# A change to a kernel

A Trainium2 kernel in Tile. Each change is traced through the code before it is run; then its result is given, and at the end why.

## The inputs

From the reference program:

~~~python
D_MODEL = 1024
BATCH = 1
SEQ = 512
DEPTH = 1
SSM_GROUP_CH = 16
SSM_WIDTH = D_MODEL // 2
SSM_GROUPS = SSM_WIDTH // SSM_GROUP_CH
SSM_STATE = 64
DT_MIN = 1e-3
DT_MAX = 1e-1
GMLP_WIDTH = D_MODEL // 2
GMLP_HEADS = 8
GMLP_HEAD_DIM = GMLP_WIDTH // GMLP_HEADS
CHUNK = 128
PROJ_WIDTH = SSM_WIDTH + 2 * GMLP_WIDTH + 2 * D_MODEL
N_EXPERTS = 32
TOP_K = 4
D_EXPERT = D_MODEL
SWIGLU_LIMIT = 7.0
SWIGLU_ALPHA = 1.702
ROUTE_BLOCK = 128
N_MOD = 6
EPS = 1e-6
kernel_name = 'hybrid_s5_gmlp_moe_block'
_first_inputs = setup_inputs
_narrow_inputs = setup_inputs
~~~

The reference program's inputs, by name, type and shape:

~~~text
x: float32 [1, 512, 1024]
c: float32 [1, 1024]
ada_w: float32 [1, 1024, 6144]
ada_b: float32 [1, 6144]
norm1_g: float32 [1, 1024]
w_in: float32 [1, 1024, 3584]
ssm_a_re: float32 [1, 32, 64]
ssm_a_im: float32 [1, 32, 64]
ssm_log_dt: float32 [1, 32]
ssm_b_re: float32 [1, 32, 64, 16]
ssm_b_im: float32 [1, 32, 64, 16]
ssm_c_re: float32 [1, 32, 16, 64]
ssm_c_im: float32 [1, 32, 16, 64]
ssm_d: float32 [1, 512]
ssm_glu_w: float32 [1, 512, 512]
ssm_glu_b: float32 [1, 512]
w_branch_a: float32 [1, 512, 1024]
gmlp_ln_g: float32 [1, 512]
gmlp_ln_b: float32 [1, 512]
gmlp_ws: float32 [1, 8, 128, 128]
gmlp_bs: float32 [1, 8, 128]
w_branch_b: float32 [1, 512, 1024]
w_out: float32 [1, 1024, 1024]
norm2_g: float32 [1, 1024]
router_w: float32 [1, 1024, 32]
router_b: float32 [1, 32]
moe_w_in: float32 [1, 32, 1024, 2048]
moe_b_in: float32 [1, 32, 2048]
moe_w_out: float32 [1, 32, 1024, 1024]
moe_b_out: float32 [1, 32, 1024]
final_g: float32 [1024]
~~~

## The kernel

This version passes the check below. Parts that the changes do not touch are left out, as marked.

~~~python
import math
from contextlib import ExitStack, nullcontext
import concourse.bass as bass
import concourse.tile as tile
from concourse import mybir
from concourse.bass import ds
from concourse._compat import with_exitstack
F32 = mybir.dt.float32
F32R = mybir.dt.float32r
BF16 = mybir.dt.bfloat16
I32 = mybir.dt.int32
U32 = mybir.dt.uint32
AF = mybir.ActivationFunctionType
OP = mybir.AluOpType
MAGIC = 12582912.0
TWO_PI_A = 6.28125
TWO_PI_B = 0.0019350051879882812
TWO_PI_C = 2.0 * math.pi - TWO_PI_A - TWO_PI_B
INV_TWO_PI = 1.0 / (2.0 * math.pi)
LN2_A = 0.693359375
LN2_B = math.log(2.0) - LN2_A
EPS = 1e-6
RSQRT_MAGIC = 1597463007.0
S, D = 512, 1024
# ... lines 25 to 28 left out
def dap(src, offset, dims):
    return bass.AP(tensor=src.tensor, offset=src.offset + offset, ap=dims)
@with_exitstack
def tile_hybrid_block(ctx: ExitStack, tc: tile.TileContext, x, c, ada_w, ada_b, norm1_g, w_in,
                      ssm_a_re, ssm_a_im, ssm_log_dt, ssm_b_re, ssm_b_im, ssm_c_re, ssm_c_im,
                      ssm_d, ssm_glu_w, ssm_glu_b, w_branch_a, gmlp_ln_g, gmlp_ln_b, gmlp_ws,
                      gmlp_bs, w_branch_b, w_out, norm2_g, router_w, router_b, moe_w_in,
                      moe_b_in, moe_w_out, moe_b_out, final_g, out, dbg=None, upto=99, nh=20, n_exp=NE, pf=(4, 7, 9, 11)):
    nc = tc.nc
    v, sc, pe, gp = nc.vector, nc.scalar, nc.tensor, nc.gpsimd
    PS = bass.MemoryType.PSUM
    const = ctx.enter_context(tc.tile_pool(name="const", bufs=1))
    big = ctx.enter_context(tc.tile_pool(name="big", bufs=nh))
    dram = ctx.enter_context(tc.tile_pool(name="dram", bufs=1, space=bass.MemoryType.DRAM))
    front = ExitStack()
    sm = front.enter_context(tc.tile_pool(name="sm", bufs=1))
# ... lines 45 to 49 left out
    psm = front.enter_context(tc.tile_pool(name="psm", bufs=4, space=PS))
    def H(shape, dt=F32, name="h"):
        return big.tile(shape, dt, tag="H", name=name)
    def G():
        return psg.tile([128, 512], F32, tag="g", name="g")
    def M():
        return psm.tile([128, 512], F32, tag="m", name="m")
    def dump(name, ap):
        if dbg is not None and name in dbg:
            gp.dma_start(dbg[name], ap)
    jp = sm.tile([128, 128], I32, name="jp")
    gp.iota(jp, pattern=[[1, 128]], base=0, channel_multiplier=-1)
    ident = const.tile([128, 128], F32, name="ident")
    v.tensor_scalar(ident, jp, 0.0, None, op0=OP.is_equal)
    halfpi = const.tile([128, 1], F32, name="halfpi")
    v.memset(halfpi, math.pi / 2)
# ... lines 66 to 82 stand in the diff
        return t
    def ada_load(vec):
        t = []
        for kk in range(4):
            w = H([128, 2, 1024], name="adaw")
            sy.dma_start(w, dap(ada_w, 2 * kk * 128 * 6144 + vec * 1024,
                                [[6144, 128], [128 * 6144, 2], [1, 1024]]))
            t.append(w)
        return t
    def wload(src, width, k0, col):
        w = H([128, 4, 512], name="wraw")
        sy.dma_start(w, dap(src, k0 * 128 * width + col, [[width, 128], [128 * width, 4], [1, 512]]))
        return w
    def wloads(src, width, K, col):
        return [wload(src, width, k0, col) for k0 in range(0, K, 4)]
# ... lines 98 to 117 stand in the diff
            sy.dma_start(cdup[:, a, :, h, :], dap(src, 0, [[64, 128], [8192, 4], [1, 64]]))
    v.tensor_copy(rt[64:80, :].rearrange("p (a b) -> p a b", a=2),
# ... lines 120 to 262 stand in the diff
            for q in range(4):
                pe.matmul(ps[32 * q:32 * q + 32, 0:256], cTr[:, k, :],
                          w[k // 2][:, k % 2, 256 * q:256 * q + 256], start=(k == 0), stop=(k == 7))
        return ps
    def to_cols(row, name):
        ps = M()
        for j in range(2):
            pe.transpose(ps[:, 128 * j:128 * j + 128], row[:, 128 * j:128 * j + 128], ident)
        col = sm.tile([128, 8], F32, name=name)
        v.tensor_copy(col.rearrange("p (q j) -> p q j", j=2),
                      ps[:, 0:256].rearrange("p (j q r) -> p q j r", j=2, q=4)[:, :, :, 0])
        return col
    splits, split_done = [], [0]
    def product(acts, channel_major, evac, raws, lo=gp):
        P = dict(acts=acts, cm=channel_major, evac=evac, ws={}, base=len(splits), n=len(acts) // 2)
        for kp in range(P["n"]):
            splits.append((P, kp, raws[kp // 2][:, 2 * (kp % 2):2 * (kp % 2) + 2, :], lo))
        return P
    def split_to(n):
        for P, kp, raw, lo in splits[split_done[0]:n]:
            whi = wsp.tile([128, 2, 512], F32R, tag="whi", name="whi")
            wlo = wsp.tile([128, 2, 512], F32R, tag="wlo", name="wlo")
            split(whi, wlo, raw, lo)
            P["ws"][kp] = (whi, wlo)
        split_done[0] = max(split_done[0], min(n, len(splits)))
    def block(P, kp, m):
        whi, wlo = P["ws"][kp]
        ms = slice(128 * m, 128 * m + 128)
        for kk in range(2):
            k = 2 * kp + kk
            ahi, alo = P["acts"][k]
            if P["cm"]:
                trips = [(whi[:, kk, ms], ahi), (whi[:, kk, ms], alo), (wlo[:, kk, ms], ahi)]
            else:
                trips = [(ahi[:, ms], whi[:, kk, :]), (alo[:, ms], whi[:, kk, :]), (ahi[:, ms], wlo[:, kk, :])]
            for n, (l, r) in enumerate(trips):
                pe.matmul(P["ps"][m], l, r, start=(k == 0 and n == 0), stop=(k == 2 * P["n"] - 1 and n == 2))
        if kp == P["n"] - 1:
            P["evac"](m, P["ps"][m])
    def step(P, kp, ahead=2, bank=G):
        if kp == 0:
            P["ps"] = [bank() for _ in range(4)]
        split_to(P["base"] + kp + 1 + ahead)
        for m in range(4):
            block(P, kp, m)
# ... lines 308 to 322 stand in the diff
        def xx(a_):
            return a_[:, k0:k0 + 4].unsqueeze(2).to_broadcast([128, 4, 4, 16])
        re, im, p, q = [tmp[:, n].rearrange("p (k t h) -> p k t h", k=4, t=4) for n in range(4)]
        gp.tensor_mul(q, cc(1), xx(xim))
        v.tensor_mul(re, cc(0), xx(xre))
        gp.tensor_mul(p, cc(1), xx(xre))
        v.tensor_mul(im, cc(0), xx(xim))
        v.tensor_sub(re, re, q)
        if neg:
            v.scalar_tensor_tensor(im, im, -1.0, p, op0=OP.mult, op1=OP.subtract)
        else:
            v.tensor_add(im, im, p)
        for d, s_ in ((dre, re), (dim, im)):
# ... lines 336 to 342 stand in the diff
        for a_ in range(2):
            ps = M()
            for j in range(4):
                pe.transpose(ps[:, 128 * j:128 * j + 128], Be[qd][a_][:, j], ident)
            sc.activation(BT[a_][:, 4 * qd:4 * qd + 4].rearrange("p a b -> p (a b)"), ps, AF.Copy)
    def t2(shape=(128, 512), name="t2"):
        return wsp.tile(list(shape), F32, tag="t2", bufs=2, name=name)
    hhi = [H([128, 4, 512], F32R, name="hhi") for _ in range(2)]
    hlo = [H([128, 4, 512], F32R, name="hlo") for _ in range(2)]
    hT = [(hhi[k // 4][:, k % 4, :], hlo[k // 4][:, k % 4, :]) for k in range(8)]
    us = dram.tile([512, 4, 128], F32, name="us")
    zs = dram.tile([128, 16, 128], F32, name="zs")
    def evac_u(m, ps):
        t = wsp.tile([128, 4, 128], F32, tag="t2", bufs=2, name="uT")
# ... lines 357 to 399 stand in the diff
    icb = iota_c.unsqueeze(1).to_broadcast([128, 16, 128])
    gp.tensor_mul(ct, ph.unsqueeze(2).to_broadcast([128, 16, 128]), icb)
    for qd in range(2, 4):
        operators_b(qd)
    v.tensor_scalar(ct, ct, MAGIC, MAGIC, op0=OP.add, op1=OP.subtract)
    for pr in range(16):
# ... lines 406 to 412 stand in the diff
        ps = M()
        for blk in range(4):
            pe.transpose(ps[:, 128 * blk:128 * blk + 128],
                         cdup[:, a, blk].rearrange("p a b -> p (a b)"), ident)
        pv = ps.rearrange("p (k g h) -> p k g h", g=2, h=16)
        for h in range(2):
            sc.activation(csel[64 * h:64 * h + 64, a], pv[64 * h:64 * h + 64, :, h, :], AF.Copy)
    v.tensor_scalar(cneg, csel[:, 1], -1.0, None, op0=OP.mult)
# ... lines 421 to 427 stand in the diff
    U = H([128, 16, 128], name="U")
    for t in range(4):
        sy.dma_start(U[32 * t:32 * t + 32], dap(us, 128 * t, [[512, 32], [32 * 512, 16], [1, 128]]))
    kps = psm.tile([128, 512], F32, tag="m", name="kps")
    for qd in range(4):
        for j in range(4):
            pr = 4 * qd + j
            pe.matmul(kps[:, 16 * pr:16 * pr + 16], Be[qd][0][:, j], csel[:, 0, pr], start=True, stop=False)
            pe.matmul(kps[:, 16 * pr:16 * pr + 16], Be[qd][1][:, j], cneg[:, pr], start=False, stop=True)
    pidx = ssm.tile([128, 4], F32, name="pidx")
    pi = sm.tile([128, 2], I32, name="pi")
    gp.iota(pi[:, 0:1], pattern=[[0, 1]], base=0, channel_multiplier=1)
    v.tensor_scalar(pi[:, 1:2], pi[:, 0:1], 4, 1, op0=OP.arith_shift_right, op1=OP.bitwise_and)
    v.tensor_copy(pidx[:, 1:2], pi[:, 1:2])
    v.tensor_scalar(pidx[:, 0:1], pidx[:, 1:2], -1.0, 1.0, op0=OP.mult, op1=OP.add)
    CC = [H([128, 16, 128], name="CC") for _ in range(2)]
    IM = H([128, 16, 4, 32], name="IM")
    for t in CC + [IM]:
        gp.memset(t, 0.0)
    for qd in range(4):
        qs = slice(4 * qd, 4 * qd + 4)
        expand(CC[0][:, qs], CC[1][:, qs], LC, csel[:, 0], csel[:, 1], ex[qd][:, 0], 4 * qd, True)
    km = H([128, 16, 2, 16], name="km")
    for g in range(2):
        v.tensor_scalar(km[:, :, g], kps[:, 0:256].rearrange("p (k h) -> p k h", h=16),
                        pidx[:, g:g + 1], None, op0=OP.mult)
    v.tensor_mul(kd[96:128], ident[96:128, 96:128].unsqueeze(1).to_broadcast([32, 16, 32]),
                 d_c[96:128].unsqueeze(2).to_broadcast([32, 16, 32]))
    kmv = km.rearrange("p k g h -> p k (g h)")
    v.tensor_add(kmv[96:128], kmv[96:128], kd[96:128])
    for t in range(4):
        sy.dma_start(IM[0:32 * (t + 1), :, t, :], kmv[32 * (3 - t):128])
    step(pgu, 0)
    step(pgu, 1)
    state = {}
    def scan_in(qd):
        k0 = 4 * qd
        vps = []
        for a in range(2):
            ps = M()
            for j in range(4):
                pe.matmul(ps[:, 128 * j:128 * j + 128], BT[a][:, k0 + j], U[:, k0 + j], start=True, stop=True)
            vps.append(ps)
        cq, sq = [a[:, k0:k0 + 4].rearrange("p a b -> p (a b)") for a in (ct, st)]
        wk = H([128, 4, 512], name="wk")
        v.tensor_mul(wk[:, 0], vps[0], cq)
        v.tensor_mul(wk[:, 2], vps[1], sq)
        v.tensor_mul(wk[:, 1], vps[1], cq)
        v.tensor_mul(wk[:, 3], vps[0], sq)
        v.tensor_add(wk[:, 0], wk[:, 0], wk[:, 2])
        v.tensor_sub(wk[:, 1], wk[:, 1], wk[:, 3])
        for a in range(2):
            for j in range(4):
                js = slice(128 * j, 128 * j + 128)
                v.tensor_tensor_scan(wk[:, 2 + a, js], e4[:, k0 + j:k0 + j + 1].to_broadcast([128, 128]),
# ... lines 483 to 495 left out
        state[qd] = ss
    def scan_out(qd):
        k0, ss = 4 * qd, state[qd]
        ps = M()
        for j in range(4):
            o = ps[:, 128 * j:128 * j + 128]
            pe.matmul(o, IM[:, k0 + j].rearrange("p a b -> p (a b)"), U[:, k0 + j], start=True, stop=False)
            pe.matmul(o, CC[0][:, k0 + j], ss[:, 0, j, 0:128], start=False, stop=False)
            pe.matmul(o, CC[1][:, k0 + j], ss[:, 1, j, 0:128], start=False, stop=True)
        zq = U[:, k0:k0 + 4]
        sc.activation(zq.rearrange("p a b -> p (a b)"), ps, AF.Gelu_apprx_tanh)
        nc.scalar.dma_start(zs[:, k0:k0 + 4], zq)
    sig = {}
    def gate(g, half, raws, lo=gp):
        sig[g, half] = t = H([128, 4, 512], name="sig")
        return product(hT, True, lambda m, ps, t=t: sc.activation(t[:, m], ps, AF.Sigmoid), raws, lo)
    scan_in(0)
    step(pgu, 2)
    raw_g = {}
    for g, half in ((0, 0), (0, 1)):
        raw_g[g, half] = wloads(w_in, 3584, 8, 1536 + 1024 * g + 512 * half)
    pg00 = gate(0, 0, raw_g[0, 0])
    pg01 = gate(0, 1, raw_g[0, 1])
    step(pgu, 3)
    scan_in(1)
    scan_out(0)
    step(pgv, 0)
    step(pgv, 1)
    scan_in(2)
    scan_out(1)
    step(pgv, 2)
    step(pgv, 3)
    scan_in(3)
    scan_out(2)
    step(pg00, 0)
    step(pg00, 1)
    scan_out(3)
    step(pg00, 2)
    step(pg00, 3)
    rows4 = dram.tile([4, 1024], F32, name="rows4")
    def ada_row(vec, r, w, col=None):
        rb_ = quarter_rows(ada_b, 1024 * vec)
        ps = ada_vec(vec, w)
        rv = t2(name="rv")[:, 0:256]
        if vec == 4:
            g2_ = quarter_rows(norm2_g, 0)
            v.scalar_tensor_tensor(rv, ps[:, 0:256], 1.0, rb_, op0=OP.add, op1=OP.add)
            v.tensor_mul(rv, rv, g2_)
        else:
            v.tensor_add(rv, ps[:, 0:256], rb_)
        gp.dma_start(dap(rows4, 1024 * r, [[256, 4], [1, 256]]), rv[0:128:32, :])
        return to_cols(rv, col) if col else None
    wsr = H([128, 2, 8, 128], name="wsr")
    sy.dma_start(wsr[:, 0], dap(gmlp_ws, 0, [[128, 128], [128 * 128, 8], [1, 128]]))
    lnr = H([128, 2, 512], name="lnr")
    sy.dma_start(lnr[:, 0], dap(gmlp_ln_g, 0, [[0, 128], [1, 512]]))
    sy.dma_start(lnr[:, 1], dap(gmlp_ln_b, 0, [[0, 128], [1, 512]]))
    ada2 = ada_load(2)
    raw_g[1, 0] = wloads(w_in, 3584, 8, 2560)
    pg10 = gate(1, 0, raw_g[1, 0])
    bst, mv = sm.tile([128, 4, 6], F32, name="bst"), sm.tile([128, 4, 2], F32, name="mv")
    for i in range(4):
        v.bn_stats(bst[:, i], gv[:, i])
    for i in range(4):
        v.bn_aggr(mv[:, i], bst[:, i])
    rstdv = sm.tile([128, 4], F32, name="rstdv")
    rsqrt_of(rstdv, mv[:, :, 1], sm, 4)
    step(pg01, 0)
    gp.affine_select(wsr[:, 0], wsr[:, 0], pattern=[[0, 8], [-1, 128]], compare_op=OP.is_ge, fill=0.0,
                     base=0, channel_multiplier=1)
    for i in range(4):
        v.tensor_scalar(gv[:, i], gv[:, i], mv[:, i, 0:1], rstdv[:, i:i + 1], op0=OP.subtract, op1=OP.mult)
        v.tensor_mul(gv[:, i], gv[:, i], lnr[:, 0])
        v.tensor_add(gv[:, i], gv[:, i], lnr[:, 1])
    step(pg01, 1)
    for hh in range(2):
        ps = M()
        for j in range(4):
            pe.transpose(ps[:, 128 * j:128 * j + 128], wsr[:, 0, 4 * hh + j], ident)
        sc.activation(wsr[:, 1, 4 * hh:4 * hh + 4].rearrange("p a b -> p (a b)"), ps, AF.Copy)
    step(pg01, 2)
    for hh in range(4):
        ps = M()
        for j in range(2):
            hd = 2 * hh + j
            hs = slice(64 * hd, 64 * hd + 64)
            o = ps[:, 256 * j:256 * j + 256].rearrange("p (n c) -> p n c", n=4)
            pe.matmul(o, wsr[:, 1, hd], gv[:, :, hs], start=True, stop=True)
            v.scalar_tensor_tensor(gu[:, :, hs], o, bs_c[:, hd:hd + 1], gu[:, :, hs], op0=OP.add, op1=OP.mult)
    step(pg01, 3)
    ada_row(2, 0, ada2)
    step(pg10, 0)
    umhi, umlo = H([128, 4, 512], F32R, name="umhi"), H([128, 4, 512], F32R, name="umlo")
    for k in range(4):
        ps = M()
        for n in range(4):
            pe.transpose(ps[:, 128 * n:128 * n + 128], gu[:, n, 128 * k:128 * k + 128], ident)
        split(umhi[:, k], umlo[:, k], ps)
    umT = [(umhi[:, k], umlo[:, k]) for k in range(4)]
    raw_g[1, 1] = wloads(w_in, 3584, 8, 3072)
    ada4 = ada_load(4)
    raw_b = [wloads(w_branch_b, 1024, 4, 0)]
    pg11 = gate(1, 1, raw_g[1, 1])
    step(pg10, 1)
    step(pg10, 2)
    raw_b.append(wloads(w_branch_b, 1024, 4, 512))
    def branch_b(half):
        t = sig[1, half]
        return product(umT, True, lambda m, ps: v.tensor_mul(t[:, m], ps, t[:, m]), raw_b[half])
    pb = [branch_b(0)]
    step(pg10, 3)
    g2c = ada_row(4, 1, ada4, "g2c")
    ada3 = ada_load(3)
    raw_glu = wloads(ssm_glu_w, 512, 4, 0)
    zt = H([128, 4, 512], name="zt")
    for pp in range(4):
        sy.dma_start(zt[32 * pp:32 * pp + 32].rearrange("p b (t x) -> p b t x", t=4),
                     dap(zs, 128 * pp, [[2048, 32], [512, 4], [65536, 4], [1, 128]]))
    step(pg11, 0)
    zhi, zlo = H([128, 4, 512], F32R, name="zhi"), H([128, 4, 512], F32R, name="zlo")
    split(zhi, zlo, zt)
    def evac_glu(m, ps):
        t = t2(name="gs")
        sc.activation(t, ps, AF.Sigmoid, bias=glu_bc[:, m:m + 1])
        v.tensor_mul(zt[:, m], t, zt[:, m])
        sc.activation(ahi[:, m], zt[:, m], AF.Copy)
        if low[0]:
            v.tensor_sub(*low[0])
        low[0] = (alo[:, m], zt[:, m], ahi[:, m])
        if m == 3:
            v.tensor_sub(*low[0])
            low[0] = None
    step(pg11, 1)
    step(pg11, 2)
    def evac_a(half):
        def f(m, ps):
            t = sig[0, half][:, m]
            tv = t.rearrange("p (c t) -> p c t", t=4)
            v.tensor_mul(tv, ps.rearrange("p (t c) -> p c t", t=4), tv)
            mm = t2(name="mm")
            v.tensor_add(mm, t, sig[1, half][:, m])
            sc.activation(mhi[half][:, m], mm, AF.Copy)
            if low[0]:
                v.tensor_sub(*low[0])
            low[0] = (mlo[half][:, m], mm, mhi[half][:, m])
            if m == 3:
                v.tensor_sub(*low[0])
                low[0] = None
        return f
    step(pg11, 3)
    sh2c = ada_row(3, 2, ada3, "sh2c")
    pglu = product([(zhi[:, k], zlo[:, k]) for k in range(4)], True, evac_glu, raw_glu)
    pb.append(branch_b(1))
    steps(pb[0])
    raw_a = [wloads(w_branch_a, 1024, 4, 512 * half) for half in range(2)]
    ahi, alo = H([128, 4, 512], F32R, name="ahi"), H([128, 4, 512], F32R, name="alo")
    aT = [(ahi[:, k], alo[:, k]) for k in range(4)]
    pa = [product(aT, True, evac_a(half), raw_a[half], v) for half in range(2)]
    ada5 = ada_load(5)
# ... lines 655 to 657 left out
    for n in range(2):
        for part in range(2):
            rows_ = braw[64 * part:64 * part + 64, n]
            for a in range(2):
                nc.scalar.dma_start(rows_[:, 256 * a:256 * a + 256],
                                    dap(moe_b_in, 16 * 2048 * n + 1024 * a, [[2048, 16], [256, 4], [1, 256]]))
            nc.scalar.dma_start(rows_[:, 512:768], dap(moe_b_out, 16 * 1024 * n, [[256, 64], [1, 256]]))
    bhl = H([128, 2, 768], F32R, name="bhl")
    sc.activation(bhl, braw, AF.Copy)
# ... lines 667 to 669 left out
    si = H([128, 4, 128], I32, name="si")
    sf = H([128, 4, 128], name="sf")
    gp.iota(si[:, 0], pattern=[[1, 4], [0, 32]], base=0, channel_multiplier=0)
    gp.iota(si[:, 1], pattern=[[2, 2], [0, 64]], base=0, channel_multiplier=0)
    gp.iota(si[:, 2], pattern=[[1, 128]], base=0, channel_multiplier=0)
    gp.iota(si[:, 3], pattern=[[0, 128]], base=0, channel_multiplier=1)
# ... lines 676 to 684 left out
    steps(pb[1], 2, M)
# ... lines 686 to 690 left out
    rv = rx[:, 0:1024].rearrange("p (a n e) -> p a n e", n=2, e=32)
# ... lines 692 to 694 left out
    sy.dma_start(rw, dap(router_w, 0, [[32, 128], [128 * 32, 8], [1, 32]]))
    sy.dma_start(rb, dap(router_b, 0, [[0, 1], [1, 32]]))
    v.memset(one_row, 1.0)
    v.memset(zrow, 0.0)
    cps = M()
    for k in range(8):
        pe.matmul(cps[0:1, 0:32], sh2c[:, k:k + 1], rw[:, k], start=(k == 0), stop=(k == 7))
    v.tensor_add(rb, cps[0:1, 0:32], rb)
    v.tensor_mul(rw, rw, g2c.unsqueeze(2).to_broadcast([128, 8, 32]))
    sy.dma_start(dap(acc, S * 1024, [[512, 128], [1, 512]]), zrow)
    mhi = [H([128, 4, 512], F32R, name="mhi") for _ in range(2)]
    mlo = [H([128, 4, 512], F32R, name="mlo") for _ in range(2)]
    mT = [(mhi[k // 4][:, k % 4], mlo[k // 4][:, k % 4]) for k in range(8)]
    ada_row(5, 3, ada5)
    cps = M()
    pe.matmul(cps[:, 0:32], one_row, rb, start=True, stop=True)
    lbias = rx[:, 1920:1952]
    v.tensor_copy(lbias, cps[:, 0:32])
    raw_o = [wloads(w_out, 1024, 8, 0)]
    g1 = H([128, 1024], name="g1")
    sy.dma_start(g1, dap(rows4, 0, [[0, 128], [1, 1024]]))
    def scale_columns(half):
        for t in raw_o[half]:
            gp.tensor_mul(t, t, g1[:, 512 * half:512 * half + 512].unsqueeze(1).to_broadcast([128, 4, 512]))
    scale_columns(0)
    x2 = []
    for i in range(2):
        t = H([128, 2, 1024], name="x2")
        sy.dma_start(t, dap(x, i * 256 * 1024, [[1024, 128], [128 * 1024, 2], [1, 1024]]))
        x2.append(t)
# ... lines 725 to 780 left out
    gp.iota(iota_r, pattern=[[0, 2], [1, 64]], base=0, channel_multiplier=0,
            allow_small_or_imprecise_dtypes=True)
    v.tensor_scalar(rep64, iota_r, ptok, None, op0=OP.is_equal)
    gp.iota(iota_r, pattern=[[0, 4], [1, 32]], base=0, channel_multiplier=0,
            allow_small_or_imprecise_dtypes=True)
# ... lines 786 to 805 left out
        ps = M()
        for k in range(4):
            pe.transpose(ps[:, 128 * k:128 * k + 128], xx[:, 128 * k:128 * k + 128], ident)
        xT = wsp.tile([128, 512], F32, tag="t2", bufs=2, name="xT")
# ... lines 810 to 812 left out
        ps = M()
# ... lines 814 to 818 left out
    def after_out(half, m, ps):
        xx = x2[m // 2][:, m % 2]
        hs = slice(512 * half, 512 * half + 512)
# ... lines 822 to 832 left out
        for _ in range(3):
# ... lines 834 to 931 left out
    rt = ctx.enter_context(tc.tile_pool(name="rt", bufs=1, side="right", reuse_waits="tile"))
# ... lines 933 to 937 left out
    cps = M()
# ... lines 939 to 944 left out
    def tables(t, n, reps, tab, mul, o, ps_, tile_):
        N = len(reps)
        r = tile_("slt")[0:n]
        sc.activation(r, t[0:n, 0:64], AF.Copy)
        ps = ps_()
# ... lines 950 to 952 left out
        iv, em = [tile_(n).rearrange("p (n e) -> p n e", e=32)[:, 0:N] for n in ("iv", "em")]
# ... lines 954 to 958 left out
    def front_tile(n):
        return sm.tile([128, 64], F32, name=n)
# ... lines 961 to 981 left out
        gp.indirect_dma_start(out=dst, out_offset=None, in_=rows_,
                              in_offset=bass.IndirectOffsetOnAxis(ap=idx, axis=0),
                              bounds_check=n * S - 1, oob_is_err=False)
# ... lines 985 to 997 left out
        ps = PT()
# ... lines 999 to 1007 left out
        sc.activation(sg, g, AF.Sigmoid, scale=ALPHA)
# ... lines 1009 to 1015 left out
        p = [pab.tile([128, 512], F32, tag=f"pu{u}", name="pu") for u in range(2)]
# ... lines 1017 to 1051 left out
        gp.indirect_dma_start(out=rows_, out_offset=bass.IndirectOffsetOnAxis(ap=icol, axis=0),
                              in_=y, in_offset=None, compute_op=OP.add)
# ... lines 1054 to 1132 left out
    with tc.manual_schedule(engines={mybir.EngineType.PE}):
# ... lines 1134 to 1151 left out
def kernel(**inputs):
# ... lines 1153 to 1157 left out
    for name in _INS:
        a = np.ascontiguousarray(inputs[name])
        arrays[f"in_{name}"] = a
        args.append(nc.dram_tensor(f"in_{name}", a.shape, mybir.dt.from_np(a.dtype),
                                   kind="ExternalInput").ap())
    args.append(nc.dram_tensor("out", (1, S, D), F32, kind="ExternalOutput").ap())
# ... lines 1164 to 1167 left out
~~~

## The check

Each version is built for the chip and then run in the instruction-level simulator with its race detector on. The run must end, and the outputs must be finite and agree with the reference within bounds. A version can fail by a data race, a semaphore race, a deadlock, NaN or inf, wrong values, a read of memory that it has not written, or a refusal by the build. The simulator fills memory that was never written with NaN and refuses most reads of bytes that still belong to an earlier tile. Tile gives a tile its slot at its first write; tiles of one tag take their slots in the order in which the code first writes them, while other ready work may be reordered; a deadlock over slots is found when the kernel is built. The race detector takes semaphore waits and drains, with what follows from them, as order. Queue order serves between TensorE's matmuls and transposes, except in the row-tile case below; on another engine it does not order a compute instruction's write after an earlier compute instruction's read, whatever the distance. It also counts as data races, when nothing orders them, two engines on one PSUM bank and 32-partition quadrant, reads included; two matmuls from different row tiles of one tiling mode into one bank and quadrant; and two Pool instructions in which different Q7 cores both read or both write the same 16 partitions, the cores being counted from each operand's start partition. A wait on an engine's compute instruction covers its earlier compute instructions. Most reads of SBUF or PSUM bytes last written under another tensor's name are refused, padding included.

## Change 1, to the kernel above

~~~diff
--- before.py
+++ after.py
@@ -66,17 +66,23 @@
     iota_c = sm.tile([128, 128], F32, name="iota_c")
     gp.iota(iota_c, pattern=[[1, 128]], base=0, channel_multiplier=0,
             allow_small_or_imprecise_dtypes=True)
+    ET = mybir.EngineType
+    ordered = tc.manual_schedule(engines={ET.PE, ET.DVE, ET.Activation, ET.Pool})
+    ordered.__enter__()
     sy = nc.sync
     rt, sml = ssm.tile([128, 128], F32, name="rt"), ssm.tile([128, 34], F32, name="sml")
-    cR = sm.tile([8, 128], F32, name="cR")
+    rows = sm.tile([64, 128], F32, name="rows")
     v.memset(rt, 0.0)
+    v.memset(rows, 0.0)
     sy.dma_start(sml[64:80, 0:2], dap(ssm_log_dt, 0, [[2, 16], [1, 2]]))
     sy.dma_start(rt[0:16, :], dap(ssm_a_re, 0, [[128, 16], [1, 128]]))
     sy.dma_start(rt[16:32, :], dap(ssm_a_im, 0, [[128, 16], [1, 128]]))
-    sy.dma_start(cR, dap(c, 0, [[128, 8], [1, 128]]))
+    sy.dma_start(rows[0:8], dap(c, 0, [[128, 8], [1, 128]]))
     gp.dma_start(sml[96:112, 2:34], dap(ssm_d, 0, [[32, 16], [1, 32]]))
-    gp.dma_start(rt[40:44, :], dap(ssm_glu_b, 0, [[128, 4], [1, 128]]))
-    gp.dma_start(rt[44:52, :], dap(gmlp_bs, 0, [[128, 8], [1, 128]]))
+    gp.dma_start(rows[8:24], dap(ada_b, 0, [[128, 16], [1, 128]]))
+    gp.dma_start(rows[24:32], dap(norm1_g, 0, [[128, 8], [1, 128]]))
+    gp.dma_start(rows[32:36], dap(ssm_glu_b, 0, [[128, 4], [1, 128]]))
+    gp.dma_start(rows[36:44], dap(gmlp_bs, 0, [[128, 8], [1, 128]]))
     def quarter_rows(src, offset):
         t = wsp.tile([128, 256], F32, tag="rb", bufs=3, name="rb")
         gp.dma_start(t, dap(src, offset, [[256, 4], [0, 32], [1, 256]]))
@@ -98,20 +104,21 @@
     xt = []
     for i in range(2):
         t = H([128, 2, 1024], name="xt")
-        sy.dma_start(t, dap(x, i * 256 * 1024, [[1024, 128], [128 * 1024, 2], [1, 1024]]))
+        for j in range(2):
+            sy.dma_start(t[:, j], dap(x, (2 * i + j) * 128 * 1024, [[1024, 128], [1, 1024]]))
         xt.append(t)
+    ada_h = {}
+    raw_in = {0: []}
     par = H([128, 8, 16, 16], name="par")
     bre, bim, csel, cneg = par[:, 0], par[:, 1], par[:, 2:4], par[:, 4]
     kd = par[:, 5:7].rearrange("p a b c -> p (a b c)").rearrange("p (a b) -> p a b", a=16)
-    sy.dma_start(bre, dap(ssm_b_re, 0, [[16, 128], [2048, 16], [1, 16]]))
-    sy.dma_start(bim, dap(ssm_b_im, 0, [[16, 128], [2048, 16], [1, 16]]))
-    r_b1 = quarter_rows(ada_b, 1024)
-    r_g1 = quarter_rows(norm1_g, 0)
-    r_b0 = quarter_rows(ada_b, 0)
-    ada1 = ada_load(1)
-    raw_in = {0: [wload(w_in, 3584, 0, 0)]}
-    ada0 = ada_load(0)
-    raw_in[0].append(wload(w_in, 3584, 4, 0))
+    for half in range(2):
+        for vec in (1, 0):
+            ada_h[vec, half] = wloads(ada_w, 6144, 8, 1024 * vec + 512 * half)
+        raw_in[0].append(wload(w_in, 3584, 4 * half, 0))
+        if half == 0:
+            sy.dma_start(bre, dap(ssm_b_re, 0, [[16, 128], [2048, 16], [1, 16]]))
+            sy.dma_start(bim, dap(ssm_b_im, 0, [[16, 128], [2048, 16], [1, 16]]))
     cdup = H([128, 2, 4, 2, 64], name="cdup")
     for a, src in ((0, ssm_c_re), (1, ssm_c_im)):
         for h in range(2):
@@ -120,143 +127,165 @@
                   sml[64:80, 0:2].unsqueeze(2).to_broadcast([16, 2, 64]))
     v.tensor_copy(rt[96:112, :].rearrange("p (a b) -> p a b", a=4),
                   sml[96:112, 2:34].unsqueeze(1).to_broadcast([16, 4, 32]))
-    def rsqrt_of(dst, ms, pool, n):
+    def rsqrt_steps(dst, ms, pool, n):
         t = pool.tile([128, n], F32, tag="rs_t", bufs=2, name="rs_t")
         u = pool.tile([128, n], F32, tag="rs_u", bufs=2, name="rs_u")
-        v.tensor_scalar(t, ms, EPS, None, op0=OP.add)
-        v.tensor_scalar(dst.bitcast(I32), t.bitcast(I32), -0.5, RSQRT_MAGIC, op0=OP.mult, op1=OP.add)
+        yield v.tensor_scalar(t, ms, EPS, None, op0=OP.add)
+        yield v.tensor_scalar(dst.bitcast(I32), t.bitcast(I32), -0.5, RSQRT_MAGIC, op0=OP.mult, op1=OP.add)
         for _ in range(3):
-            v.tensor_mul(u, dst, dst)
-            v.tensor_mul(u, u, t)
-            v.tensor_scalar(u, u, -0.5, 1.5, op0=OP.mult, op1=OP.add)
-            v.tensor_mul(dst, dst, u)
+            yield v.tensor_mul(u, dst, dst)
+            yield v.tensor_mul(u, u, t)
+            yield v.tensor_scalar(u, u, -0.5, 1.5, op0=OP.mult, op1=OP.add)
+            yield v.tensor_mul(dst, dst, u)
+    def rsqrt_of(dst, ms, pool, n):
+        for _ in rsqrt_steps(dst, ms, pool, n):
+            pass
     def split(dst_hi, dst_lo, src, lo=v):
         sc.activation(dst_hi, src, AF.Copy)
         lo.tensor_sub(dst_lo, src, dst_hi)
+    later = []
+    class Later:
+        def __init__(self, engine):
+            self.engine = engine
+        def __getattr__(self, op):
+            return lambda *a, **k: later.append(lambda: getattr(self.engine, op)(*a, **k))
+    lv, ls = Later(v), Later(sc)
+    def later_run(n):
+        for f in later[:n]:
+            f()
+        del later[:n]
     def tt(shape, name):
         return ssm.tile([128] + list(shape), F32, name=name)
     rps = M()
     pe.transpose(rps[:, 0:128], rt, ident)
     cols = tt([128], "cols")
     v.tensor_copy(cols, rps[:, 0:128])
+    vps = M()
+    pe.transpose(vps[:, 0:64], rows, ident[0:64, 0:64])
+    cT = sm.tile([128, 8], F32, name="cT")
+    sc.activation(cT, vps[:, 0:8], AF.Silu)
+    vecs = sm.tile([128, 36], F32, name="vecs")
+    b0_c, b1_c, g1_c = vecs[:, 0:8], vecs[:, 8:16], vecs[:, 16:24]
+    glu_bc, bs_c = vecs[:, 24:28], vecs[:, 28:36]
     are, aim = cols[:, 0:16], cols[:, 16:32]
-    keep = sm.tile([128, 12], F32, name="keep")
-    v.tensor_copy(keep, cols[:, 40:52])
-    glu_bc, bs_c = keep[:, 0:4], keep[:, 4:12]
     ldt, d_c = cols[:, 64:80], cols[:, 96:112]
     t1, t2, t3 = tt([16], "t1"), tt([16], "t2"), tt([16], "t3")
     kk_, ff_ = tt([16], "kk"), tt([16], "ff")
-    v.tensor_scalar(kk_, ldt, 1.0 / math.log(2.0), MAGIC, op0=OP.mult, op1=OP.add)
-    v.tensor_scalar(kk_, kk_, MAGIC, None, op0=OP.subtract)
-    v.tensor_scalar(kk_, kk_, -1000.0, 1000.0, op0=OP.max, op1=OP.min)
-    v.scalar_tensor_tensor(ff_, kk_, -LN2_A, ldt, op0=OP.mult, op1=OP.add)
-    v.scalar_tensor_tensor(ff_, kk_, -LN2_B, ff_, op0=OP.mult, op1=OP.add)
-    v.tensor_scalar(ff_, ff_, -1.0, 1.0, op0=OP.max, op1=OP.min)
+    lv.tensor_scalar(kk_, ldt, 1.0 / math.log(2.0), MAGIC, op0=OP.mult, op1=OP.add)
+    lv.tensor_scalar(kk_, kk_, MAGIC, None, op0=OP.subtract)
+    lv.tensor_scalar(kk_, kk_, -1000.0, 1000.0, op0=OP.max, op1=OP.min)
+    lv.scalar_tensor_tensor(ff_, kk_, -LN2_A, ldt, op0=OP.mult, op1=OP.add)
+    lv.scalar_tensor_tensor(ff_, kk_, -LN2_B, ff_, op0=OP.mult, op1=OP.add)
+    lv.tensor_scalar(ff_, ff_, -1.0, 1.0, op0=OP.max, op1=OP.min)
     pw = tt([16], "pw")
-    v.tensor_scalar(pw, ff_, 1.0 / 5040.0, None, op0=OP.mult)
+    lv.tensor_scalar(pw, ff_, 1.0 / 5040.0, None, op0=OP.mult)
     for n in (720.0, 120.0, 24.0, 6.0, 2.0, 1.0):
-        v.scalar_tensor_tensor(pw, pw, 1.0 / n, ff_, op0=OP.add, op1=OP.mult)
-    v.tensor_scalar(kk_, kk_, -127.0, 127.0, op0=OP.max, op1=OP.min)
-    v.tensor_scalar(kk_, kk_, 127.0, 8388608.0, op0=OP.add, op1=OP.mult)
+        lv.scalar_tensor_tensor(pw, pw, 1.0 / n, ff_, op0=OP.add, op1=OP.mult)
+    lv.tensor_scalar(kk_, kk_, -127.0, 127.0, op0=OP.max, op1=OP.min)
+    lv.tensor_scalar(kk_, kk_, 127.0, 8388608.0, op0=OP.add, op1=OP.mult)
     ki = ssm.tile([128, 16], I32, name="ki")
-    v.tensor_copy(ki, kk_)
+    lv.tensor_copy(ki, kk_)
     dt = tt([16], "dt")
-    v.scalar_tensor_tensor(dt, pw, 1.0, ki.bitcast(F32), op0=OP.add, op1=OP.mult)
+    lv.scalar_tensor_tensor(dt, pw, 1.0, ki.bitcast(F32), op0=OP.add, op1=OP.mult)
     aa, th = tt([16], "aa"), tt([16], "th")
-    v.tensor_mul(aa, are, dt)
-    v.tensor_mul(th, aim, dt)
+    lv.tensor_mul(aa, are, dt)
+    lv.tensor_mul(th, aim, dt)
     def reduce_angle(dst, src, kt):
-        v.tensor_scalar(kt, src, INV_TWO_PI, MAGIC, op0=OP.mult, op1=OP.add)
-        v.tensor_scalar(kt, kt, MAGIC, None, op0=OP.subtract)
-        v.scalar_tensor_tensor(dst, kt, -TWO_PI_A, src, op0=OP.mult, op1=OP.add)
-        v.scalar_tensor_tensor(dst, kt, -TWO_PI_B, dst, op0=OP.mult, op1=OP.add)
-        v.scalar_tensor_tensor(dst, kt, -TWO_PI_C, dst, op0=OP.mult, op1=OP.add)
-        v.tensor_scalar(dst, dst, -math.pi, math.pi, op0=OP.max, op1=OP.min)
+        lv.tensor_scalar(kt, src, INV_TWO_PI, MAGIC, op0=OP.mult, op1=OP.add)
+        lv.tensor_scalar(kt, kt, MAGIC, None, op0=OP.subtract)
+        lv.scalar_tensor_tensor(dst, kt, -TWO_PI_A, src, op0=OP.mult, op1=OP.add)
+        lv.scalar_tensor_tensor(dst, kt, -TWO_PI_B, dst, op0=OP.mult, op1=OP.add)
+        lv.scalar_tensor_tensor(dst, kt, -TWO_PI_C, dst, op0=OP.mult, op1=OP.add)
+        lv.tensor_scalar(dst, dst, -math.pi, math.pi, op0=OP.max, op1=OP.min)
     r1 = tt([16], "r1")
     reduce_angle(r1, th, t1)
     em, ta = tt([16], "em"), tt([16], "ta")
-    v.tensor_scalar(ta, aa, -100.0, 100.0, op0=OP.max, op1=OP.min)
-    v.tensor_scalar(ta, ta, 1.0 / 64.0, None, op0=OP.mult)
-    v.tensor_scalar(em, ta, 1.0 / math.factorial(13), None, op0=OP.mult)
+    lv.tensor_scalar(ta, aa, -100.0, 100.0, op0=OP.max, op1=OP.min)
+    lv.tensor_scalar(ta, ta, 1.0 / 64.0, None, op0=OP.mult)
+    lv.tensor_scalar(em, ta, 1.0 / math.factorial(13), None, op0=OP.mult)
     for n in range(12, 0, -1):
-        v.scalar_tensor_tensor(em, em, 1.0 / math.factorial(n), ta, op0=OP.add, op1=OP.mult)
+        lv.scalar_tensor_tensor(em, em, 1.0 / math.factorial(n), ta, op0=OP.add, op1=OP.mult)
     for _ in range(6):
-        v.scalar_tensor_tensor(em, em, 2.0, em, op0=OP.add, op1=OP.mult)
+        lv.scalar_tensor_tensor(em, em, 2.0, em, op0=OP.add, op1=OP.mult)
     e1 = tt([16], "e1")
-    v.tensor_scalar(e1, em, 1.0, None, op0=OP.add)
+    lv.tensor_scalar(e1, em, 1.0, None, op0=OP.add)
     sn, cs, sh = tt([16], "sn"), tt([16], "cs"), tt([16], "sh")
-    sc.activation(sn, r1, AF.Sin)
-    sc.activation(sh, r1, AF.Sin, scale=0.5)
-    sc.activation(t2, r1, AF.Abs)
-    sc.activation(cs, t2, AF.Sin, scale=-1.0, bias=halfpi)
+    ls.activation(sn, r1, AF.Sin)
+    ls.activation(sh, r1, AF.Sin, scale=0.5)
+    ls.activation(t2, r1, AF.Abs)
+    ls.activation(cs, t2, AF.Sin, scale=-1.0, bias=halfpi)
     LB = tt([2, 4, 16], "LB")
     LC = tt([2, 4, 16], "LC")
-    v.memset(LB[:, 0, 3], 1.0)
-    v.memset(LB[:, 1, 3], 0.0)
-    v.tensor_mul(LC[:, 0, 0], e1, cs)
-    v.tensor_mul(LC[:, 1, 0], e1, sn)
+    lv.memset(LB[:, 0, 3], 1.0)
+    lv.memset(LB[:, 1, 3], 0.0)
+    lv.tensor_mul(LC[:, 0, 0], e1, cs)
+    lv.tensor_mul(LC[:, 1, 0], e1, sn)
     def cmul(dr, di, ar, ai, br, bi, p, q):
-        v.tensor_mul(p, ar, br)
-        v.tensor_mul(q, ai, bi)
-        v.tensor_sub(dr, p, q)
-        v.tensor_mul(p, ar, bi)
-        v.tensor_mul(q, ai, br)
-        v.tensor_add(di, p, q)
+        lv.tensor_mul(p, ar, br)
+        lv.tensor_mul(q, ai, bi)
+        lv.tensor_sub(dr, p, q)
+        lv.tensor_mul(p, ar, bi)
+        lv.tensor_mul(q, ai, br)
+        lv.tensor_add(di, p, q)
     for n in range(1, 4):
         cmul(LC[:, 0, n], LC[:, 1, n], LC[:, 0, n - 1], LC[:, 1, n - 1], LC[:, 0, 0], LC[:, 1, 0], t1, t2)
     for n in range(3):
-        v.tensor_copy(LB[:, :, 2 - n], LC[:, :, n])
+        lv.tensor_copy(LB[:, :, 2 - n], LC[:, :, n])
     lre, lim = tt([16], "lre"), tt([16], "lim")
-    v.tensor_mul(t1, sh, sh)
-    v.tensor_mul(t2, em, cs)
-    v.scalar_tensor_tensor(lre, t1, -2.0, t2, op0=OP.mult, op1=OP.add)
-    v.tensor_copy(lim, LC[:, 1, 0])
+    lv.tensor_mul(t1, sh, sh)
+    lv.tensor_mul(t2, em, cs)
+    lv.scalar_tensor_tensor(lre, t1, -2.0, t2, op0=OP.mult, op1=OP.add)
+    lv.tensor_copy(lim, LC[:, 1, 0])
     rden = tt([16], "rden")
-    v.tensor_mul(t1, are, are)
-    v.tensor_mul(t2, aim, aim)
-    v.tensor_add(t1, t1, t2)
-    v.reciprocal(rden, t1)
+    lv.tensor_mul(t1, are, are)
+    lv.tensor_mul(t2, aim, aim)
+    lv.tensor_add(t1, t1, t2)
+    lv.reciprocal(rden, t1)
     wre, wim = tt([16], "wre"), tt([16], "wim")
-    v.tensor_mul(t1, lre, are)
-    v.tensor_mul(t2, lim, aim)
-    v.tensor_add(t1, t1, t2)
-    v.tensor_mul(wre, t1, rden)
-    v.tensor_mul(t1, lim, are)
-    v.tensor_mul(t2, lre, aim)
-    v.tensor_sub(t1, t1, t2)
-    v.tensor_mul(wim, t1, rden)
+    lv.tensor_mul(t1, lre, are)
+    lv.tensor_mul(t2, lim, aim)
+    lv.tensor_add(t1, t1, t2)
+    lv.tensor_mul(wre, t1, rden)
+    lv.tensor_mul(t1, lim, are)
+    lv.tensor_mul(t2, lre, aim)
+    lv.tensor_sub(t1, t1, t2)
+    lv.tensor_mul(wim, t1, rden)
     CB = tt([2, 4, 16], "CB")
     p4, q4 = tt([4, 16], "p4"), tt([4, 16], "q4")
     cmul(CB[:, 0], CB[:, 1], LB[:, 0], LB[:, 1], wre.unsqueeze(1).to_broadcast([128, 4, 16]),
          wim.unsqueeze(1).to_broadcast([128, 4, 16]), p4, q4)
     e4 = tt([16], "e4")
-    v.tensor_mul(e4, e1, e1)
-    v.tensor_mul(e4, e4, e4)
+    lv.tensor_mul(e4, e1, e1)
+    lv.tensor_mul(e4, e4, e4)
     r4 = tt([16], "r4")
-    v.tensor_scalar(t3, r1, 4.0, None, op0=OP.mult)
+    lv.tensor_scalar(t3, r1, 4.0, None, op0=OP.mult)
     reduce_angle(r4, t3, t1)
     ph, phh, phl = tt([16], "ph"), tt([16], "phh"), tt([16], "phl")
-    v.tensor_scalar(ph, r4, INV_TWO_PI, None, op0=OP.mult)
-    v.tensor_scalar(phh, ph, 192.0, None, op0=OP.add)
-    v.tensor_scalar(phh, phh, 192.0, None, op0=OP.subtract)
-    v.tensor_sub(phl, ph, phh)
+    lv.tensor_scalar(ph, r4, INV_TWO_PI, None, op0=OP.mult)
+    lv.tensor_scalar(phh, ph, 192.0, None, op0=OP.add)
+    lv.tensor_scalar(phh, phh, 192.0, None, op0=OP.subtract)
+    lv.tensor_sub(phl, ph, phh)
     ssq8, ssq = sm.tile([128, 2, 4], F32, name="ssq8"), sm.tile([128, 4], F32, name="ssq")
     for i in range(4):
         for j in range(2):
             sc.activation(G(), xt[i // 2][:, i % 2, 512 * j:512 * j + 512], AF.Square, scale=1.0 / 32.0,
                           accum_out=ssq8[:, j, i:i + 1])
+    later_run(4)
+    cTr = sm.tile([128, 8, 32], F32, name="cTr")
+    v.tensor_copy(cTr, cT.unsqueeze(2).to_broadcast([128, 8, 32]))
+    v.tensor_copy(vecs, vps[:, 8:44])
+    later_run(12)
     v.tensor_add(ssq, ssq8[:, 0], ssq8[:, 1])
     rstd1 = sm.tile([128, 4], F32, name="rstd1")
-    rsqrt_of(rstd1, ssq, sm, 4)
+    for _ in rsqrt_steps(rstd1, ssq, sm, 4):
+        later_run(1)
     for i in range(4):
-        v.tensor_scalar(xt[i // 2][:, i % 2, :], xt[i // 2][:, i % 2, :], rstd1[:, i:i + 1], None,
-                        op0=OP.mult)
-    cps = M()
-    pe.transpose(cps[:, 0:8], cR, ident[0:8, 0:8])
-    cT = sm.tile([128, 8], F32, name="cT")
-    sc.activation(cT, cps[:, 0:8], AF.Silu)
-    cTr = sm.tile([128, 8, 32], F32, name="cTr")
-    v.tensor_copy(cTr, cT.unsqueeze(2).to_broadcast([128, 8, 32]))
+        if i % 2:
+            v.tensor_scalar(xt[i // 2][:, i % 2, :], xt[i // 2][:, i % 2, :], rstd1[:, i:i + 1], None,
+                            op0=OP.mult)
+        else:
+            sc.activation(xt[i // 2][:, i % 2, :], xt[i // 2][:, i % 2, :], AF.Copy, scale=rstd1[:, i:i + 1])
+        later_run(1)
     def ada_vec(vec, w):
         ps = M()
         for k in range(8):
@@ -308,15 +337,6 @@
     def steps(P, ahead=2, bank=G):
         for kp in range(P["n"]):
             step(P, kp, ahead, bank)
-    ET = mybir.EngineType
-    ex = [H([128, 2, 4, 256], name="ex") for _ in range(4)]
-    Be = [[e[:, 0, 2 * a_:2 * a_ + 2].rearrange("p a b -> p (a b)").rearrange("p (k m) -> p k m", k=4)
-           for a_ in range(2)] for e in ex]
-    for qd in range(4):
-        for a_ in range(2):
-            gp.memset(Be[qd][a_], 0.0)
-    ordered = tc.manual_schedule(engines={ET.PE, ET.DVE, ET.Activation, ET.Pool})
-    ordered.__enter__()
     def expand(dre, dim, coef, xre, xim, tmp, k0, neg):
         def cc(i):
             return coef[:, i, :, k0:k0 + 4].rearrange("p t k -> p k t").unsqueeze(3).to_broadcast([128, 4, 4, 16])
@@ -336,7 +356,6 @@
             for g in range(2):
                 dv = d.rearrange("p k (t g h) -> p k t g h", t=4, g=2)
                 sc.activation(dv[64 * g:64 * g + 64, :, :, g, :], s_[64 * g:64 * g + 64], AF.Copy)
-    BT = [H([128, 16, 128], name="BT") for _ in range(2)]
     def operators_b(qd):
         expand(Be[qd][0], Be[qd][1], CB, bre, bim, ex[qd][:, 1], 4 * qd, False)
     def transposed_b(qd):
@@ -357,43 +376,92 @@
         sc.activation(t, ps.rearrange("p (c t) -> p t c", t=4), AF.Copy)
         sy.dma_start(us[128 * m:128 * m + 128], t)
     pu = product(hT, True, evac_u, raw_in[0])
-    rv = t2(name="rv")[:, 0:256]
-    ps = ada_vec(1, ada1)
-    v.scalar_tensor_tensor(rv, ps[:, 0:256], 1.0, r_b1, op0=OP.add, op1=OP.add)
-    rv1 = t2(name="rv")[:, 0:256]
-    v.tensor_mul(rv1, rv, r_g1)
-    a1 = to_cols(rv1, "a1")
-    split_to(1)
-    for qd in range(2):
-        operators_b(qd)
-    for qd in range(2):
-        transposed_b(qd)
-    split_to(2)
-    rv = t2(name="rv")[:, 0:256]
-    ps = ada_vec(0, ada0)
-    v.tensor_add(rv, ps[:, 0:256], r_b0)
-    sh1 = to_cols(rv, "sh1")
-    low = [None]
-    def h_tile(k):
+    a1, sh1 = sm.tile([128, 8], F32, name="a1"), sm.tile([128, 8], F32, name="sh1")
+    def ada_half(vec, half, bank):
+        ps, w, hs = bank(), ada_h[vec, half], slice(4 * half, 4 * half + 4)
+        for k in range(8):
+            for q in range(4):
+                pe.matmul(ps[32 * q:32 * q + 32, 0:128], cTr[:, k, :],
+                          w[k // 4][:, k % 4, 128 * q:128 * q + 128], start=(k == 0), stop=(k == 7))
+        row = t2(name="row")[:, 0:128]
+        v.tensor_copy(row, ps[:, 0:128])
+        yield
         ps = M()
+        pe.transpose(ps[:, 0:128], row, ident)
+        col = ps[:, 0:128].rearrange("p (q r) -> p q r", q=4)[:, :, 0]
+        if vec:
+            v.scalar_tensor_tensor(a1[:, hs], col, 1.0, b1_c[:, hs], op0=OP.add, op1=OP.add)
+            later_run(1)
+            v.tensor_mul(a1[:, hs], a1[:, hs], g1_c[:, hs])
+        else:
+            v.tensor_add(sh1[:, hs], col, b0_c[:, hs])
+        yield
+    low, hps = [None], {}
+    def h_in(k):
+        hps[k] = ps = M()
         for i in range(4):
             pe.transpose(ps[:, 128 * i:128 * i + 128], xt[i // 2][:, i % 2, 128 * k:128 * k + 128], ident)
-        h32 = t2(name="h32")
-        v.tensor_scalar(h32, ps, a1[:, k:k + 1], sh1[:, k:k + 1], op0=OP.mult, op1=OP.add)
-        sc.activation(hT[k][0], h32, AF.Copy)
+    def h_low():
         if low[0]:
             v.tensor_sub(*low[0])
+        low[0] = None
+    def h_out(k):
+        h32 = t2(name="h32")
+        v.tensor_scalar(h32, hps[k], a1[:, k:k + 1], sh1[:, k:k + 1], op0=OP.mult, op1=OP.add)
+        sc.activation(hT[k][0], h32, AF.Copy)
+        h_low()
         low[0] = (hT[k][1], h32, hT[k][0])
-    for k in range(4):
-        h_tile(k)
-    step(pu, 0)
-    h_tile(4)
-    h_tile(5)
-    step(pu, 1)
-    h_tile(6)
-    h_tile(7)
-    v.tensor_sub(*low[0])
-    low[0] = None
+    half_ = [ada_half(1, 0, G), ada_half(0, 0, G), ada_half(1, 1, M), ada_half(0, 1, M)]
+    next(half_[0])
+    h_in(0)
+    later_run(5)
+    next(half_[0])
+    h_in(1)
+    later_run(8)
+    next(half_[1])
+    split_to(1)
+    later_run(5)
+    next(half_[1])
+    h_out(0)
+    h_in(2)
+    h_out(1)
+    h_low()
+    split_to(2)
+    h_in(3)
+    step(pu, 0, 0)
+    h_out(2)
+    h_out(3)
+    h_low()
+    later_run(200)
+    next(half_[2])
+    ex = [H([128, 2, 4, 256], name="ex") for _ in range(4)]
+    Be = [[e[:, 0, 2 * a_:2 * a_ + 2].rearrange("p a b -> p (a b)").rearrange("p (k m) -> p k m", k=4)
+           for a_ in range(2)] for e in ex]
+    for qd in range(4):
+        for a_ in range(2):
+            gp.memset(Be[qd][a_], 0.0)
+    BT = [H([128, 16, 128], name="BT") for _ in range(2)]
+    step(pu, 1, 0)
+    next(half_[2])
+    h_in(4)
+    operators_b(0)
+    next(half_[3])
+    h_in(5)
+    operators_b(1)
+    split_to(3)
+    next(half_[3])
+    h_out(4)
+    h_in(6)
+    h_out(5)
+    h_low()
+    transposed_b(0)
+    step(pu, 2, 1)
+    h_in(7)
+    h_out(6)
+    h_out(7)
+    h_low()
+    transposed_b(1)
+    step(pu, 3, 0)
     raw_in[1] = wloads(w_in, 3584, 8, 512)
     raw_in[2] = wloads(w_in, 3584, 8, 1024)
     ct, st = H([128, 16, 128], name="ct"), H([128, 16, 128], name="st")
@@ -406,7 +474,6 @@
         v.scalar_tensor_tensor(st[:, pr], iota_c, phh[:, pr:pr + 1], ct[:, pr], op0=OP.mult, op1=OP.subtract)
         v.scalar_tensor_tensor(st[:, pr], iota_c, phl[:, pr:pr + 1], st[:, pr], op0=OP.mult, op1=OP.add)
     v.tensor_scalar(st, st, -0.5, 0.5, op0=OP.max, op1=OP.min)
-    step(pu, 2)
     for qd in range(2, 4):
         transposed_b(qd)
     for a in range(2):
@@ -421,7 +488,6 @@
     gu, gv = H([128, 4, 512], name="gu"), H([128, 4, 512], name="gv")
     pgu, pgv = [product(hT, False, lambda m, ps, dst=dst: sc.activation(dst[:, m], ps, AF.Gelu_apprx_tanh),
                         raw_in[1 + g]) for g, dst in ((0, gu), (1, gv))]
-    step(pu, 3)
     sc.activation(ct, st, AF.Abs)
     sc.activation(ct, ct, AF.Sin, scale=-6.2831845, bias=halfpi)
     sc.activation(st, st, AF.Sin, scale=6.2831845)
~~~

### Trace

1. The diff, hunk by hunk.
   - Setup: `manual_schedule` for PE, DVE, Activation and Pool is entered earlier. `rows` [64,128] replaces `cR` and the `rt[40:52]` loads.
   - Loads: `xt` arrives by two DMAs per tile. `ada_h[vec, half]` (2 H tiles each) replaces `ada_load`. The `quarter_rows` calls go.
   - Scalar chain: `rsqrt_steps` becomes a generator, `Later` defers the S5 constant chain, and `cT` and `vecs` come from `vps`.
   - Two `xt` scalings move to ACT.
   - `ex`, `Be` and their memsets move later (tag H), as does `BT`.
   - Pipeline: `ada_half`, `h_in`, `h_out` and `h_low` use tags t2, g and m. `step(pu, k)` is called with smaller `ahead`.
   - Removed: `step(pu, 2)` after the `st` clamp, and `step(pu, 3)` after `pgu, pgv = [product(...`.

2. Does `rows` map to the right columns? The loads are c 0:8, ada_b 8:24, norm1_g 24:32, ssm_glu_b 32:36 and gmlp_bs 36:44. `vecs` copies `vps[:, 8:44]`, 36 columns: b0 0:8, b1 8:16, g1 16:24, glu 24:28, bs 28:36. The slices agree. `v.memset(rows, 0.0)` covers rows 44:64 before the transpose. Closed.

3. Does a deferred instruction run too late? The chain has: 19 up to `th`, 6 reducing the angle (25), 22 up to `e1` (47), 4 activations (51), 4 for LB and LC (55), 18 `cmul` (73), 3 copies (76), 4, 4 and 8 (92), 6 for CB (98), 2 for `e4` (100), 7 (107), 4 (111). `later_run(200)` stands before `operators_b(0)`, the first reader of `CB`, and before `ph` is read. Arguments are bound at the deferring call, so the later `def t2` changes nothing. Closed.

4. Is the half-row algebra right? Column q of half h is channel 512h+128q+p. The weights start at column 1024·vec+512·half, and the matmul takes `128 * q:128 * q + 128`. The result goes to `a1[:, 4h+q]`, and `h_out(k)` reads `a1[:, k:k + 1]`. The four quadrants of `ps` are all written, so `row` is full. Each `start=(k == 0)` clears only the quadrant it writes, which is the zero region the Trainium skill's PSUM page gives. `scalar_tensor_tensor` has one PSUM input, `col`; `b1_c` is SBUF. Closed.

5. Does `sc.activation(..., AF.Copy, scale=rstd1[:, i:i + 1])` suit ScalarE? The Trainium skill's ScalarE page allows a [128,1] pointer scale. `rstd1` is complete, since the `rsqrt_steps` loop is exhausted first. Closed.

6. PSUM tag m has 4 slots. `h_in(0)`, col0, `h_in(1)`, col1: by the last of these `rps` and `vps` have been read by `cols` and `vecs`. Before `h_in(2)`, col0, col1 and hps0 have been read. In the second half, at most hps4, hps5 and one column tile are alive, then hps6 and two from `transposed_b(0)`. Tag g: the four pu accumulators are taken at `step(pu, 0, 0)`, and halves 2 and 3 use `M`. Tag t2 has 2 slots: two consecutive `h_out` calls hold two, and `h_low` follows before the next `row`. Closed.

7. Splits: `split_to(1)`, `split_to(2)`, `split_to(3)`, then `step(pu, 2, 1)` gives 0+2+1+1 = 4, and `step(pu, 3, 0)` gives 0+3+1+0 = 4. No pu split is missing. Nothing of pgu is split here, because its base is 4. In the old code `step(pu, 3)` came after `pgu` was made, with `ahead=2`: `split_to(0+3+1+2)` = 6. That split pgu's kp 0 and 1, the whole of `raws[0]`, i.e. `raw_in[1][0]`. Now the first split of pgu is in `step(pgu, 0)`, after the CC, IM and km code. Question: does the H tag need that slot before then?

8. H slots early, with `nh=20`: xt 2, par 1, ten loads and cdup make 14. The two first ada halves (4 tiles) are read before `h_out(0)`, so 10, plus hhi[0] and hlo[0] is 12. Before `ex`, raw_in[0][0] and ada_h[1,1] (2) go: 9, plus ex 4 is 13. Then hhi[1], hlo[1] and BT come while ada_h[0,1] goes. Under 20 throughout. Closed.

9. H slots later, in order of first write. After `step(pu, 3, 0)`, xt, all ada tiles and raw_in[0] are spent. Held:
   - par: 1 (`csel`, `cneg`, `kd` still needed);
   - hhi, hlo: 4 (total 5), read by every block of pgu and later;
   - ex: 4 (9), read as `Be` by kps and as tmp `ex[qd][:, 0]` in the CC `expand`;
   - BT: 2 (11), read in `scan_in`;
   - raw_in[1], raw_in[2]: 4 (15), `wloads(..., 8, ...)` giving 2 each, first written before `ct`;
   - ct, st: 2 (17);
   - U: 1 (18). cdup is released by the csel transposes before this, so it is not counted. gu and gv are first written only at `step(pgu, 3)`, so they are not counted;
   - CC: 2 (20);
   - IM: the 21st.

10. Does the passing version fit the same count? There, `raw_in[1][0]` has been split by `step(pu, 3)` before `U`, so IM is the 20th and fits exactly. After `expand` the four ex tiles free, so km fits. The count agrees with `nh=20`. The call that could give another `nh` is left out; the default and the exact fit point to 20.

11. Can any of the 20 be released before `gp.memset(t, 0.0)` on IM? Candidates in code order:
   - ex: its last readers are the CC `expand` calls, whose `gp.tensor_mul(q, ...)` come after the IM memset in Pool's order.
   - raw_in[1][0]: its readers are the ACT copy and Pool `tensor_sub` of `split`, issued from `step(pgu, 0)`, after `for t in CC + [IM]` on Pool.
   - par: `kd` is used after `km`, after `expand`.
   - U, BT, ct, st: `scan_in(0)`, which comes later and whose `scan_out` needs IM.
   - CC: written by `expand`, later.

   Pool is among the `manual_schedule` engines, so its order is kept as written. The IM memset waits for a slot whose release needs a Pool instruction behind it. That is a cycle.

12. Could the sync loads for raw_in[2] yield their slots? Tiles of one tag are first written in code order, and raw_in[2] precedes `ct`, `U`, `CC` and IM. They hold slots and cannot step aside. The cycle stands.

13. Weighing: the new reads, copies and banks of steps 2 to 6 close. The fault is the removed look-ahead of `step(pu, 3)`, which used to release `raw_in[1][0]` before IM. Without it 21 H tiles must be alive in 20 slots, on every schedule. The forecast is a deadlock over H slots, found when the kernel is built, before any value is computed. The remaining doubt is a different `nh` at the unprinted call.

Verdict before the run: it deadlocks (chance of passing: 8 in 100).

### Result

The version deadlocked.

~~~text
DeadlockException: Deadlock detected!
Tile IM_908 (needed by I-911, InstMemset from kernel.py::512) is waiting for a slot of tag 'H' of pool 'big' (bufs=20); all of that tag's slots are held by BT_537, BT_538, CC_906, CC_907, U_862, ct_761, ex_525, ex_526, ex_527, ex_528, hhi_256, hhi_257, hlo_258, hlo_259, par_108, st_762, wraw_753, wraw_755, wraw_757, wraw_759.
If the tiles on a line above must be live at the same time, raise bufs= for their tag or give some of them another tag.
  line 1230, in kernel: with tile.TileContext(nc) as tc:
~~~

## Trying a fix

Step 9 counted it: `IM_908` is the 21st `H` tile for `bufs=20`, and the listed holders match its count, the four `wraw` tiles being `raw_in[1]` and `raw_in[2]`. The repair restores the two `pgu` splits of step 7 that released `raw_in[1][0]` before `IM`.

~~~diff
--- before.py
+++ after.py
@@ -489,4 +489,5 @@
     pgu, pgv = [product(hT, False, lambda m, ps, dst=dst: sc.activation(dst[:, m], ps, AF.Gelu_apprx_tanh),
                         raw_in[1 + g]) for g, dst in ((0, gu), (1, gv))]
+    split_to(6)
     sc.activation(ct, st, AF.Abs)
     sc.activation(ct, ct, AF.Sin, scale=-6.2831845, bias=halfpi)
~~~

`pgu` has base 4, so `split_to(6)` splits its kp 0 and 1, the only readers of `raw_in[1][0]`, before the `IM` memset in Pool order. `IM` then takes the 20th slot. The `whi` and `wlo` demand is what the old `step(pu, 3)` had at this place, and `step(pgu, 0)` splits only kp 2. The remaining risk is a race or wrong value in the reordered front that the deadlock hid; the closed steps make it small. Chance of passing: 84 in 100.

The patched version passed the check.

The pass confirms that releasing one raw-load slot before the `IM` memset ends the deadlock, and that no race or wrong value was hidden behind it; the patched version was not run on a chip. The patch cures the fault. It keeps the whole reordered front and gives up only the freedom to run those two `pgu` splits after the setup of `CC` and `IM`. Making `pgu` before `step(pu, 3, 0)` and restoring its look-ahead is another place to mend.

## Why change 1 failed

The rule is the check's own: tiles of one tag are first written in code order, and a tile takes its slot at that write. A write that needs a slot whose release stands behind it on an engine kept in written order can never run. Before the change, the default `ahead=2` of `step(pu, 3)`, called once `pgu` existed, reached past `pu` into `pgu` and kept the live count at exactly `nh`.

On a chip. The build stops while the instructions are being ordered, so no program exists and nothing reaches a chip.

The trace in hindsight. Steps 7 and 9 to 11 decided it: the lost look-ahead, the count of live tiles, and Pool order behind the memset.

Step 9 is false in "gu and gv are first written only at `step(pgu, 3)`": gu is, but gv's first write is in `step(pgv, 3)`. The count is unaffected, since both come after IM.

Step 10 took `nh=20` from the default, with the call left out; the message settles it.

To carry over. When steps with a look-ahead are moved ahead of the product they used to prefetch, or their `ahead` is cut, recount the live tiles of the raw-load tag at each later first write, and check whether the release sits behind that write on an engine whose order is fixed.
